# Second-half LayerNorm mean: chunk totals on GpSimd and a single ones-matmul, in place of eight accumulating matmuls beside the first FFN

A Trainium2 kernel in raw Bass, reviewed for correctness before it was run.

## The reference

~~~python
import math
import jax, jax.numpy as jnp
from jax import lax
import numpy as np
D_MODEL = 1024
BATCH = 1
SEQ = 1024
DEPTH = 2
N_A_LAYERS = DEPTH // 2
N_B_LAYERS = DEPTH - N_A_LAYERS
CONV_WIDTH = 31
N_HEADS = 8
HEAD_DIM = D_MODEL // N_HEADS // 2
V_DIM = 2 * HEAD_DIM
QK_WIDTH = N_HEADS * 2 * HEAD_DIM
V_WIDTH = N_HEADS * V_DIM
D_FF = -(-(8 * D_MODEL) // (3 * 256)) * 256
Q_BLOCK = 128
EPS = 1e-6
kernel_name = "yoco_conformer_diffattn_alibi"
def rmsnorm(x, g):
    x32 = x.astype(jnp.float32)
    y = x32 * lax.rsqrt(jnp.mean(x32 * x32, axis=-1, keepdims=True) + EPS)
    return (y * g.astype(jnp.float32)).astype(x.dtype)
def layernorm(x, g, b):
    x32 = x.astype(jnp.float32)
    mu = jnp.mean(x32, axis=-1, keepdims=True)
    xc = x32 - mu
    y = xc * lax.rsqrt(jnp.mean(xc * xc, axis=-1, keepdims=True) + EPS)
    return (y * g.astype(jnp.float32) + b.astype(jnp.float32)).astype(x.dtype)
def alibi_slopes():
    return jnp.asarray((2.0 ** (-8.0 * np.arange(1, N_HEADS + 1) / N_HEADS)).astype(np.float32))
def conformer_conv(h, pw1_w, pw1_b, dw_w, dw_b, ln_g, ln_b, pw2_w, pw2_b):
    u = h @ pw1_w + pw1_b
    a, gate = jnp.split(u, 2, axis=-1)
    u = a * jax.nn.sigmoid(gate)
    u = lax.conv_general_dilated(
        u, dw_w[:, None, :].astype(u.dtype), window_strides=(1,),
        padding=((CONV_WIDTH - 1, 0),),
        dimension_numbers=("NWC", "WIO", "NWC"),
        feature_group_count=D_MODEL) + dw_b
    u = jax.nn.silu(layernorm(u, ln_g, ln_b))
    return u @ pw2_w + pw2_b
def diff_attention(h, k, v, w_q, lam_q1, lam_k1, lam_q2, lam_k2, subln_g, w_o, lambda_init):
    B, S, _ = h.shape
    q = (h @ w_q).reshape(B, S, N_HEADS, 2, HEAD_DIM)
    lam = (jnp.exp(jnp.sum(lam_q1.astype(jnp.float32) * lam_k1.astype(jnp.float32)))
           - jnp.exp(jnp.sum(lam_q2.astype(jnp.float32) * lam_k2.astype(jnp.float32)))
           + lambda_init)
    slopes = alibi_slopes()
    scale = HEAD_DIM ** -0.5
    outs = []
    for i in range(S // Q_BLOCK):
        end = (i + 1) * Q_BLOCK
        q_blk = q[:, i * Q_BLOCK:end]
        k_pre = k[:, :end]
        v_pre = v[:, :end]
        s = jnp.einsum("bqhcd,bkhcd->bhcqk", q_blk, k_pre,
                       preferred_element_type=jnp.float32) * scale
        t_pos = i * Q_BLOCK + jnp.arange(Q_BLOCK)
        s_pos = jnp.arange(end)
        dist = (t_pos[:, None] - s_pos[None, :]).astype(jnp.float32)
        bias = jnp.where(dist >= 0, -slopes[:, None, None] * dist, -jnp.inf)
        p = jax.nn.softmax(s + bias[None, :, None], axis=-1)
        attn = p[:, :, 0] - lam * p[:, :, 1]
        outs.append(jnp.einsum("bhqk,bkhe->bqhe", attn.astype(v.dtype), v_pre))
    o = jnp.concatenate(outs, axis=1)
    o = rmsnorm(o, subln_g) * (1.0 - lambda_init)
    return o.reshape(B, S, V_WIDTH) @ w_o
def swiglu(h, w1, w3, w2):
    return (jax.nn.silu(h @ w1) * (h @ w3)) @ w2
def setup_inputs(seed: int = 0) -> dict:
    key = jax.random.key(seed)
    ks = iter(jax.random.split(key, 32))
    f32 = jnp.float32
    def nrm(shape, scale):
        return jax.random.normal(next(ks), shape, f32) * scale
    def gain(shape):
        return 1.0 + nrm(shape, 0.02)
    D = D_MODEL
    return {
        "x": nrm((BATCH, SEQ, D), 1.0),
        "conv_norm_g": gain((N_A_LAYERS, D)),
        "pw1_w": nrm((N_A_LAYERS, D, 2 * D), D ** -0.5),
        "pw1_b": nrm((N_A_LAYERS, 2 * D), 0.02),
        "dw_w": nrm((N_A_LAYERS, CONV_WIDTH, D), CONV_WIDTH ** -0.5),
        "dw_b": nrm((N_A_LAYERS, D), 0.02),
        "conv_ln_g": gain((N_A_LAYERS, D)),
        "conv_ln_b": nrm((N_A_LAYERS, D), 0.02),
        "pw2_w": nrm((N_A_LAYERS, D, D), D ** -0.5),
        "pw2_b": nrm((N_A_LAYERS, D), 0.02),
        "kv_norm_g": gain((D,)),
        "w_k": nrm((D, QK_WIDTH), D ** -0.5),
        "w_v": nrm((D, V_WIDTH), D ** -0.5),
        "attn_norm_g": gain((N_B_LAYERS, D)),
        "w_q": nrm((N_B_LAYERS, D, QK_WIDTH), D ** -0.5),
        "lambda_q1": nrm((N_B_LAYERS, HEAD_DIM), 0.1),
        "lambda_k1": nrm((N_B_LAYERS, HEAD_DIM), 0.1),
        "lambda_q2": nrm((N_B_LAYERS, HEAD_DIM), 0.1),
        "lambda_k2": nrm((N_B_LAYERS, HEAD_DIM), 0.1),
        "subln_g": gain((N_B_LAYERS, V_DIM)),
        "w_o": nrm((N_B_LAYERS, V_WIDTH, D), V_WIDTH ** -0.5),
        "ffn_norm_g": gain((DEPTH, D)),
        "ffn_w1": nrm((DEPTH, D, D_FF), D ** -0.5),
        "ffn_w3": nrm((DEPTH, D, D_FF), D ** -0.5),
        "ffn_w2": nrm((DEPTH, D_FF, D), D_FF ** -0.5),
        "final_norm_g": gain((D,)),
    }
def reference(x, conv_norm_g, pw1_w, pw1_b, dw_w, dw_b, conv_ln_g, conv_ln_b, pw2_w, pw2_b,
              kv_norm_g, w_k, w_v, attn_norm_g, w_q, lambda_q1, lambda_k1, lambda_q2, lambda_k2,
              subln_g, w_o, ffn_norm_g, ffn_w1, ffn_w3, ffn_w2, final_norm_g):
    B, S, _ = x.shape
    k = None
    v = None
    for layer in range(DEPTH):
        if layer < N_A_LAYERS:
            x = x + conformer_conv(rmsnorm(x, conv_norm_g[layer]), pw1_w[layer], pw1_b[layer],
                                   dw_w[layer], dw_b[layer], conv_ln_g[layer], conv_ln_b[layer],
                                   pw2_w[layer], pw2_b[layer])
        else:
            j = layer - N_A_LAYERS
            lambda_init = 0.8 - 0.6 * math.exp(-0.3 * layer)
            x = x + diff_attention(rmsnorm(x, attn_norm_g[j]), k, v, w_q[j],
                                   lambda_q1[j], lambda_k1[j], lambda_q2[j], lambda_k2[j],
                                   subln_g[j], w_o[j], lambda_init)
        x = x + swiglu(rmsnorm(x, ffn_norm_g[layer]), ffn_w1[layer], ffn_w3[layer], ffn_w2[layer])
        if layer == N_A_LAYERS - 1:
            kv_in = rmsnorm(x, kv_norm_g)
            k = (kv_in @ w_k).reshape(B, S, N_HEADS, 2, HEAD_DIM)
            v = (kv_in @ w_v).reshape(B, S, N_HEADS, V_DIM)
    return rmsnorm(x, final_norm_g)
_drawn_inputs = setup_inputs
def setup_inputs(seed=0):
    import zlib
    import numpy as np
    out = dict(_drawn_inputs(seed))
    spreads = {}
    factors = {'conv_norm_g': 3.462,
     'pw1_b': 2.898,
     'conv_ln_g': 2.968,
     'conv_ln_b': 3.198,
     'kv_norm_g': 4.477,
     'attn_norm_g': 6.401,
     'lambda_k2': 4.003,
     'subln_g': 6.205,
     'ffn_norm_g': 2.88,
     'final_norm_g': 2.812}
    for name, (base, spread) in spreads.items():
        noise = np.random.default_rng([zlib.crc32(name.encode()), seed]).standard_normal(out[name].shape)
        drawn = base * np.exp(spread * noise) if base else spread * noise
        out[name] = __import__('jax').numpy.asarray(drawn.astype(out[name].dtype))
    for name, factor in factors.items():
        out[name] = (out[name] * factor).astype(out[name].dtype)
    return out
~~~

## The kernel before

This version passed the check below.

Parts that the change does not touch are left out, as marked.

~~~python
import math
from contextlib import ExitStack
from dataclasses import dataclass
import concourse.bass as bass
from concourse import mybir
F32 = mybir.dt.float32
F32R = mybir.dt.float32r
F16 = mybir.dt.float16
ALU = mybir.AluOpType
ACT = mybir.ActivationFunctionType
AX_X = mybir.AxisListType.X
P = 128
D = 1024
T = 1024
HT = 512
KC = D // P
TB = T // P
F = 2816
FC = F // P
CW = 31
PAD = CW - 1
HEADS = 8
HD = 64
EPS = 1e-6
LAMBDA_INIT = 0.8 - 0.6 * math.exp(-0.3)
QK_SCALE = HD ** -0.5
Q_SHIFT = 2.0 ** -9
MASKED = -65504.0
RING = 4
LA, LB = 0, 1
@dataclass(frozen=True)
class Ffn:
    layer: int
# ... lines 34 to 73 left out
BEHIND = (5, 4)
AGAIN = PW1 + 2 * KC
# ... lines 76 to 80 left out
WO0 = ATT0 + 3 * HEADS
F1 = Ffn(1, (LA, LB), (4,), WO0 + KC + 1, F0B.result0 + F0B.results(), 2 * FC, 2 * FC, 6 * KC, True)
TAIL = F1.block0 + F1.blocks()
BLOCKS = TAIL
CHUNKS0 = F1.sizes[0]
UNITS = FC - CHUNKS0
PRODUCTS = 7
ALL_PRODUCTS = PRODUCTS * UNITS
USLOTS = 8
HC = KC // 2
A11, S2, A12, S1, S3, S4, A22 = range(PRODUCTS)
E_Q6, E_11, E_U4, E_22, E_U3, E_12, E_21 = range(1, 8)
READS = 7
UBANKS = (6, 7, 4, 5, 0, 1, 2, 3)
PAIRS = FC // 2
FIRST = (0, PAIRS, 1, PAIRS + 1)
D_11, D_12, D_S2, D_S1, D_S3, D_S4, D_22 = range(PRODUCTS)
STEPS_D = PRODUCTS * PAIRS
DOWN_BANKS = ((2, 3, 6, 7), (4, 5, 0, 1))
def each(*adds):
    return [(n, *add) for n in range(HC) for add in adds]
DOWN_ADDS = (each(("sum", (0, 0))), each(("product", (0, 0))),
             each(("product", "sum")) + each(("sum", (0, 1))), each(("product", (0, 1)), ("product", (1, 1))),
             each(("product", "sum")) + each(("sum", (1, 1))), each(("product", (0, 1))) + each(("sum", (1, 0))),
             each(("product", (1, 0))))
ADD_FROM = 4
T_1, T_2, T_3, T_4 = range(4)
HIDDEN_SUM = {D_22: T_4, D_S3: T_3, D_S2: T_2, D_S1: T_1}
RINGED = {D_12: (0, 1), D_S2: (1, 0), D_S1: (0, 0), D_S4: (0, 1), D_22: (1, 1)}
KEPT = {D_11: (0, 0), D_S2: (1, 1)}
SUMS_OF = {D_S2: 2, D_S1: 1, D_S4: 1}
DRING = 6
SUM_AHEAD = 2
GRING = 8
EARLY = 4
AHEAD = 8
# ... lines 117 to 119 left out
LOAD_STEPS = [d for d in range(STEPS_D) if d // PAIRS != D_S3]
LOAD_SEMS = 8
# ... lines 122 to 126 left out
HIDDEN_LOADS = [d for d in range(STEPS_D) if not from_tiles(d)]
# ... lines 128 to 143 left out
Y_BLOCKS = (4, 5, 6, 7, 0, 1, 2, 3)
PAIRS1 = ((0, LA), (0, LB), (1, LA), (2, LA), (1, LB), (2, LB), (3, LA), (4, LA), (3, LB), (5, LA), (6, LA), (7, LA),
          (6, LB), (7, LB), (5, LB), (4, LB))
RAW_FROM, RAW_TO = 2, 6
# ... lines 148 to 151 left out
SHARE = (12, 14, 14, 13, 13, 12, 12, 12)
SHARE_B = 14
TAP_BUFS = 3
LOW_AT = {(0, 9): 4, (0, 12): 5, (2, 15): 6, (4, 2): 10, (4, 8): 11, (4, 12): 12, (4, 16): 13, (5, 4): 14, (5, 9): 15}
GLU_AT = {(0, 5): (0, LB), (0, 18): (1, LA), (1, 14): (2, LA), (2, 12): (1, LB), (3, 15): (4, LA), (4, 7): (3, LB),
          (5, 12): (6, LA), (6, 5): (7, LA), (7, 6): (6, LB), (7, 16): (7, LB)}
JOIN_AT = {(1, 8): 0, (2, 8): 1, (3, 3): 2, (4, 5): 3, (5, 8): 4, (6, 6): 5, (7, 6): 6}
SQUARES_V, SQUARES_G = (3, 5, 7), (2, 4, 6)
# ... lines 160 to 173 left out
def results_through(b):
# ... lines 175 to 186 left out
    return F1.result0 + 2 * (b - F1.block0 + 1)
SUM_LN_A, SUM_F0A, SUM_LN_B, SUM_F0B, SUM_ATT_A, SUM_ATT_B, SUM_F1 = range(7)
ADDED_UP = (SUM_LN_A, SUM_F0A, SUM_LN_B, SUM_F0B, SUM_ATT_A, SUM_ATT_B, SUM_F1)
SUM_MATMULS = (1, 1, 1, 1, 1, 1, 2)
def square(v, k, hf=0):
    return v * KC + k if v < SUM_F1 else v * KC + 2 * k + hf
def sums_through(v, j):
    return sum(SUM_MATMULS[:v]) + j + 1
def adds_for(v):
    return len(SQUARES_V) if v == SUM_LN_A else KC - 1
def squares_added(v, k, hf=0):
    return sum(map(adds_for, ADDED_UP[:ADDED_UP.index(v)])) + (k if v < SUM_F1 else 2 * k - 1 + hf)
Y_TURN_AT = {(D_22, 5): 0, (D_22, 6): 1, (D_22, 7): 2, (D_22, 8): 3}
PARTED = (4, 5)
def y_behind(d):
    return Y_TURN_AT.get((d // PAIRS, d % PAIRS)) if d >= 0 else None
OP_PW1, OP_LN_A, OP_F0A, OP_LN_B, OP_F0B, OP_ATT, OP_F1 = 0, 2, 3, 4, 5, 6, 8
TAPS0 = 16
VEC_BEHIND = 3
LAST_X = 3 * P
BLOCKS_PER_CHUNK = 6
CONV_OPS = on_vector(LB, 0) + 2
JOIN_SLOT = 10
LAST_JOIN_AT, MEAN_LAG = KC * BLOCKS_PER_CHUNK + 2, 5
CENTRE_AT, SUM_AT, ROOT_AT, SCALE_AT, SPLIT_AT = 55, 56, 61, 62, 64
ATT_SPLIT_AT, ATT_ROOT_AT = 4, 14
FILL = [(1, 1, 1, 1), (2, 2, 0, 0), (2, 2, 1, 0), (2, 2, 1, 0), (2, 1, 2, 1), (2, 2, 2, 1), (3, 2, 2, 1), (4, 2, 2, 1)]
LAST_FILL = [(2, 2, 2, 1), (2, 2, 2, 1), (2, 2, 2, 1), (2, 2, 2, 1), (3, 2, 2, 1), (3, 2, 2, 1), (3, 2, 2, 1),
             (5, 2, 2, 2)]
LAST = HEADS - 1
OUT_LEAD = 3
ORDER = [(0, 2, 1, 3, 4, 5)] + [(0, 1, 2, 3, 4, 5)] * (HEADS - 2) + [(0, 2, 4, 1, 3, 5)]
RESULTS = [(n, LA) for n in range(4)] + [(n, LB) for n in range(4)] + [(n, hf) for n in range(4, KC) for hf in (LA, LB)]
STORED = HEADS - 2
OPERAND_AT = {(LAST - 1, 6): ((0, LA), (1, LA), (2, LA)),
              (LAST - 1, 7): ((3, LA), (4, LA), (5, LA), (6, LA)), (LAST, 0): ((0, LB), (1, LB), (2, LB)),
              (LAST, 1): ((3, LB), (4, LB), (5, LB)), (LAST, 3): ((6, LB),), (LAST, 7): ((7, LA),)}
WO_AT = {(LAST - 1, 6): 0, (LAST - 1, 7): 1, (LAST, 0): 2, (LAST, 1): 3}
def projected_through(h, m):
    return 6 * h + ORDER[h].index(m) + 1
def result_at(n, hf):
    return RESULTS.index((n, hf))
def fill_table(h):
    return LAST_FILL if h == LAST else FILL
def unit(h, u):
# ... lines 232 to 247 left out
OUT_UNITS = LAST * 2 * KC
OUT_DONE = sum(map(sum, LAST_FILL))
OPERAND_END = min(2 * KC, len(results_through_row(TB - 1)) + 3)
# ... lines 251 to 284 left out
BANK, BEFORE = plan()
OPERAND_TURN = {key[1:]: n for n, key in enumerate(k for k in BANK if k[0] == "b")}
SPLIT_TURN = {key: n for n, key in enumerate(k for k in BANK if k[0] in "wv")}
VECS = {}
# ... lines 289 to 292 left out
NVEC = sum(r for _, r in VECS.values())
DWR = CW * KC // 2
KB = 1024
X_AT = 0
S_AT = 32 * KB
G_AT = S_AT + 64 * KB
RAW_AT = G_AT + 48 * KB
W_AT = RAW_AT + 8 * KB
RSTD_AT = W_AT + 32 * KB
R_AT = RSTD_AT + 4 * KB
SMALL_AT = R_AT + 18 * KB
UP = PAD + HT
def trunk(nc, a, out):
    with ExitStack() as ctx:
# ... lines 307 to 309 left out
        def sem(name):
            return ctx.enter_context(nc.semaphore(name))
# ... lines 312 to 314 left out
        Sl = at("Sl", [P, 2, KC, HT], F32R, S_AT + 32 * KB)
        cvB = at("cvB", [P, KC, HT], F32, S_AT + 32 * KB)
        dkeep = [[at(f"dkeep0_{k}", [P, HC, P], F32, RAW_AT + 2 * k * KB if k < 4 else S_AT + 2 * (k - 4) * KB)
                  for k in range(PAIRS)],
# ... lines 319 to 324 left out
        xn = at("xn", [P, 4, D], F32, G_AT + 17 * KB)
        cvA = at("cvA", [P, KC, HT], F32, G_AT + 17 * KB)
        tmp = at("tmp", [P, 4, HT], F32, G_AT + 33 * KB)
        sq = at("sq", [P, 2, HT], F32, G_AT + 41 * KB)
        mu = at("mu", [P, HT], F32, G_AT + 45 * KB)
        G0h = at("G0h", [P, 8, HT], F32R, G_AT)
        G0l = at("G0l", [P, 8, HT], F32R, G_AT + 16 * KB)
# ... lines 332 to 358 left out
        g_dram = nc.dram_tensor("g_dram", (FC, 2, P, HT), F32, kind="Internal").ap()
        t_dram = nc.dram_tensor("t_dram", (4, PAIRS, P, HT), F32, kind="Internal").ap()
# ... lines 361 to 390 left out
        o_dram = nc.dram_tensor("o_dram", (HEADS, P, T), F32, kind="Internal").ap()
        ident = at("ident", [P, P], F32, SMALL_AT)
        ones = at("ones", [P, P], F32, SMALL_AT + 512)
        vec = at("vec", [P, NVEC], F32, SMALL_AT + 1024)
        small = at("small", [P, 48], F32, SMALL_AT + 1024 + 416)
# ... lines 396 to 411 left out
        ps = nc.alloc_psum_tensor("ps", [P, 8, HT], F32)
        def col(name, k=0):
            return vec[:, bass.ds(VECS[name][0] + k, 1)]
        def added_up(v):
            return cacc if v in (SUM_LN_A, SUM_LN_B) else mu
        def X(k, hf):
            return xT[:, 4 * hf:4 * hf + 4, k, :]
# ... lines 419 to 442 left out
        raw_ok = sem("raw_ok")
        w_hi = sem("w_hi")
        w_lo = sem("w_lo")
        mm = sem("mm")
        s_hi = sem("s_hi")
        s_lo = sem("s_lo")
        sq_ok = sem("sq_ok")
        acc_ok = sem("acc_ok")
        sum_mm = sem("sum_mm")
        std_ok = sem("std_ok")
        rstd_ok = sem("rstd_ok")
        sig_ok = sem("sig_ok")
        u_ok = sem("u_ok")
        zero_ok = sem("zero_ok")
        pad_ok = sem("pad_ok")
        conv_s = sem("conv_s")
        p_ok = sem("p_ok")
        cg_s = sem("cg_s")
        cg_ok = sem("cg_ok")
        cv_ok = sem("cv_ok")
        mean_mm = sem("mean_mm")
        mu_ok = sem("mu_ok")
        xc_ok = sem("xc_ok")
        ln_t = sem("ln_t")
        ln_y = sem("ln_y")
        x_ok = sem("x_ok")
        t1_ok = sem("t1_ok")
        t3_ok = sem("t3_ok")
        silu_ok = sem("silu_ok")
        g_ok = sem("g_ok")
        hid_hi = sem("hid_hi")
        hid_lo = sem("hid_lo")
        add_ok = sem("add_ok")
        bias_ok = sem("bias_ok")
        pj_mm = sem("pj_mm")
        pj_ev = sem("pj_ev")
        qk_hi = sem("qk_hi")
        qk_lo = sem("qk_lo")
        s_mm = sem("s_mm")
        s_ev = sem("s_ev")
        e_ok = sem("e_ok")
        att_s = sem("att_s")
        a_ok = sem("a_ok")
# ... lines 486 to 545 left out
        Q_R, K_R, V_R = range(3)
        SLOT = {Q_R: 0, K_R: 1, V_R: 3}
# ... lines 548 to 812 left out
        def _(pool):
            pool.memset(ident[:, :], 0.0).then_inc(consts, 1)
            pool.memset(ones[:, :], 1.0).then_inc(consts, 1)
            pool.memset(eps, EPS).then_inc(consts, 1)
            pool.wait_ge(consts, 1)
            pool.affine_select(out=ident[:, :], in_=ident[:, :], compare_op=ALU.not_equal, fill=1.0, base=0,
                               pattern=[[-1, P]], channel_multiplier=1).then_inc(consts, 1)
            pool.memset(upA[:, :, 0:PAD], 0.0).then_inc(zero_ok, 1)
            def att_passed(h, r):
                if h >= HEADS:
                    return
                b = att_block(h, r)
                pool.wait_ge(raw_in[b % 2], 16 * (b // 2 + 1))
                at0 = VECS["attn_norm_g" if r == Q_R else "kv_norm_g"][0]
                g = vec[:, at0:at0 + KC].unsqueeze(2).to_broadcast([P, KC, P])
                pool.tensor_tensor(raw[b % 2][:, :, :], raw[b % 2][:, :, :], g, ALU.mult).then_inc(raw_ok, 1)
            def chunk_sums(hf, n):
                o, second, products = (cvB[:, n, :], cgB[n % 2][:, :], tapB) if hf else \
                    (cvA[:, n, :], cg[n % 2][:, :], tap)
                for i in range(2, shared(hf, n)):
                    dst = second if i % 2 else o
                    pool.wait_ge(p_ok, products_before(hf, n) + i + 1)
                    if i >= 4:
                        pool.wait_ge(cg_s, sums_before(hf, n) + i - 3)
                    pool.tensor_tensor(dst, dst, products[:, tap_turn(hf, n, i) % TAP_BUFS, :], ALU.add) \
                        .then_inc(cg_s, 1)
                pool.wait_ge(cg_s, sums_before(hf, n) + shared(hf, n) - 2)
                pool.tensor_tensor(o, o, second, ALU.add).then_inc(cg_ok, 1)
            for n in range(KC):
                chunk_sums(LA, n)
            for m, n in enumerate(SQUARES_G):
                pool.wait_ge(sq_ok, n + 1)
                if m:
                    pool.wait_ge(cg_s, sums_before(LA, KC) + m)
                pool.tensor_tensor(ln_sq[1], ln_sq[1], ln_sq[n], ALU.add).then_inc(cg_s, 1)
            for n in range(KC):
                chunk_sums(LB, n)
            att_passed(0, Q_R)
            att_passed(0, K_R)
            pool.wait_ge(s_lo, OP_F0B * KC)
            bt = bias[:, :]
            pool.iota(sc1[:, :], pattern=[[1, T]], base=-(T - P), channel_multiplier=-1,
                      allow_small_or_imprecise_dtypes=True).then_inc(bias_ok, 1)
            pool.wait_ge(bias_ok, 1)
            pool.tensor_scalar(bt, sc1[:, :], Q_SHIFT / QK_SCALE, 0.0, ALU.mult, ALU.add).then_inc(bias_ok, 1)
            def head_bias(h):
                if h:
                    pool.wait_ge(s_ev, 2 * TB * h)
                    pool.wait_ge(bias_ok, 2 * h + 2)
                pool.tensor_scalar(bt, bt, 0.5, 0.0, ALU.mult, ALU.add).then_inc(bias_ok, 1)
                pool.wait_ge(bias_ok, 2 * h + 3)
                pool.affine_select(out=bias[:, T - P:T], in_=bias[:, T - P:T], compare_op=ALU.is_ge, fill=MASKED,
                                   base=0, pattern=[[-1, P]], channel_multiplier=1).then_inc(bias_ok, 1)
            pool.wait_ge(bias_ok, 2)
            att_passed(0, V_R)
            head_bias(0)
            att_passed(1, Q_R)
            att_passed(1, K_R)
            for h in range(HEADS):
# ... lines 872 to 877 left out
        def _(act):
            def squares(v, n, src, ready, value, hf=0):
# ... lines 880 to 890 left out
                else:
                    dst = buf[:, j % 2, :]
                    if j >= 2:
                        act.wait_ge(sum_mm, sums_through(v, j - 2))
                act.activation(dst if len(src.shape) == 2 else by_block(dst), src, ACT.Square).then_inc(sq_ok, 1)
            def root(n, hf, v, j=0, bank=5):
                act.wait_ge(sum_mm, sums_through(v, j))
                act.activation(rstd[:, hf, :], ps[:, bank, :], ACT.Sqrt, bias=eps, scale=1.0 / D).then_inc(std_ok, 1)
            def hi(b):
# ... lines 900 to 946 left out
            def taps(n, i0, i1, hf=LA):
                o, second, products, up = (cvB, cgB, tapB, upB) if hf else (cvA, cg, tap, upA)
                for i in range(i0, i1):
                    j = on_vector(hf, n) + i
# ... lines 951 to 1017 left out
            taps(4, 7, 10)
            hi(14)
            taps(4, 10, SHARE[4])
            pad(5)
            hi(15)
            taps(5, 0, 3)
            gate(6, LA)
            taps(5, 3, SHARE[5])
            pad(6)
            taps(6, 0, 4)
            gate(7, LA)
            taps(6, 4, 9)
            pad(7)
            taps(6, 9, SHARE[6])
            gate(6, LB)
            taps(7, 0, 5)
            hi(16)
            hi(17)
            taps(7, 5, SHARE[7])
            gate(7, LB)
            def mean_b():
                act.wait_ge(mean_mm, 2 * KC)
                act.activation(mu[:, :], ps[:, 4, :], ACT.Copy, scale=1.0 / D).then_inc(mu_ok, 1)
            def ln_square(n):
                squares(SUM_LN_B, n, cvB[:, n, :], xc_ok, KC + n + 1)
            def ln_split(hf, n):
                c = (cvB if hf else cvA)[:, n, :]
                act.wait_ge(ln_t, KC * hf + n + 1)
                act.activation(c, c, ACT.Silu, bias=col("conv_ln_b", n),
                               scale=col("conv_ln_g", n) if hf else minus_g[:, n:n + 1]).then_inc(ln_y, 1)
                act.wait_ge(ln_y, KC * hf + n + 1)
                act.activation(Sh[:, LA, n, :], c, ACT.Copy).then_inc(s_hi, 1)
            act.activation(spare, eps, ACT.Sqrt)
            for n in range(KC):
                act.wait_ge(xc_ok, n + 1)
                if n == 7:
                    act.wait_ge(acc_ok, 1)
                act.activation(ln_sq[n], cvA[:, n, :], ACT.Square).then_inc(sq_ok, 1)
            hi(again_block(4))
            root(0, LA, SUM_LN_A)
            hi(again_block(4) + 1)
            for n in range(KC):
                ln_split(LA, n)
# ... lines 1061 to 1064 left out
            for n in range(KC):
                hi(PW2A + n + 2)
                act.wait_ge(x_ok, n + 1)
                act.activation(by_block(Sh[:, LB, n, :]), X(n, LA), ACT.Copy,
                               scale=col("ffn_norm_g", n)).then_inc(s_hi, 1)
                squares(SUM_F0A, n, X(n, LA), x_ok, n + 1)
            hi(F0A.block0 + 2)
            act.activation(spare, eps, ACT.Sqrt)
            root(1, LA, SUM_F0A)
            def ffn(f, beside):
                for i, (g, what, c, b) in enumerate(f.order()):
# ... lines 1076 to 1087 left out
            def beside_f0a(i):
                if i < KC * BLOCKS_PER_CHUNK:
                    n, part = divmod(i, BLOCKS_PER_CHUNK)
                    taps(n, SHARE_B * part // BLOCKS_PER_CHUNK, SHARE_B * (part + 1) // BLOCKS_PER_CHUNK, LB)
                if i == CENTRE_AT:
                    mean_b()
# ... lines 1094 to 1259 left out
            for j in range(len(results_through_row(TB - 1)), 2 * KC):
                if j == OPERAND_END and not operand_done:
                    operand_high(LAST, LB)
                    operand_done = True
                if RESULTS[j][1]:
                    wo_split(RESULTS[j][0] + 4)
# ... lines 1266 to 1399 left out
        def _(dve):
# ... lines 1401 to 1407 left out
            def add_square(v, n, hf=0):
                to, buf, j = (added_up(v)[:, :], sq, n - 1) if v < SUM_F1 else (acc1[:, hf, :], sq1, hf)
                dve.wait_ge(sq_ok, square(v, n, hf) + 1)
                if n > 1:
                    dve.wait_ge(acc_ok, squares_added(v, n - 1, hf))
                dve.tensor_tensor(to, to, buf[:, j % 2, :], ALU.add).then_inc(acc_ok, 1)
            def recip(n, hf):
                dve.wait_ge(std_ok, n + 1)
# ... lines 1416 to 1442 left out
            def glu(n, hf):
# ... lines 1444 to 1446 left out
                dve.scalar_tensor_tensor((upB if hf else upA)[:, n, PAD:UP], ps[:, 2 * (q % 2) + 1, :], col("pw1_b", n),
                                         tmp[:, q % 2, :], ALU.add, ALU.mult).then_inc(u_ok, 1)
            def conv(hf, n, i):
                up = upB if hf else upA
                w, before = on_vector(hf, n), vector_before(hf, n)
                part = parts[hf][n % 2]
                if i == w:
                    dve.wait_ge(conv_s, before + w)
                    dve.tensor_tensor(part, part, ps[:, 7, :], ALU.add).then_inc(conv_s, 1)
                    return
                dst = ps[:, 6 + i % 2, :]
# ... lines 1458 to 1460 left out
                if i == 0:
# ... lines 1462 to 1467 left out
                    else:
                        dve.wait_ge(s_lo, 2 * KC)
                    dve.tensor_scalar(dst, src, wj, col("dw_b", n), ALU.mult, ALU.add).then_inc(conv_s, 1)
                elif i == 1:
                    dve.tensor_scalar(dst, src, wj, None, ALU.mult).then_inc(conv_s, 1)
                else:
                    dve.wait_ge(conv_s, before + i - 1)
                    last = i == (w - 1) // 2 * 2
                    if last and n >= 2:
                        dve.wait_ge(cv_ok, KC * hf + n - 1)
                    dve.scalar_tensor_tensor(part if last else dst, src, wj, dst, ALU.mult, ALU.add).then_inc(conv_s, 1)
            def join(n, hf=LA):
                o = (cvB if hf else cvA)[:, n, :]
                dve.wait_ge(conv_s, vector_before(hf, n) + on_vector(hf, n) + 1)
                dve.wait_ge(cg_ok, KC * hf + n + 1)
                dve.tensor_tensor(o, o, parts[hf][n % 2], ALU.add).then_inc(cv_ok, 1)
            lo(2)
            lo(3)
            dve.wait_ge(lam_in, 16 * 4)
            dve.tensor_tensor(lpair[:, :, :], lamv[:, 0:4:2, :], lamv[:, 1:4:2, :], ALU.mult).then_inc(lam_s, 1)
            dve.wait_ge(lam_s, 1)
            dve.tensor_reduce(lsum, lpair[:, :, :], AX_X, ALU.add).then_inc(lam_s, 1)
            dve.wait_ge(vec_ev, 3)
            dve.tensor_scalar(sub_g, col("subln_g"), 1.0 - LAMBDA_INIT, None, ALU.mult).then_inc(lam_s, 1)
# ... lines 1492 to 1494 left out
            for n in range(KC):
# ... lines 1496 to 1503 left out
                for i in range(on_vector(LA, n) + 1):
                    if (n, i) == (1, 0):
                        dve.wait_ge(lam_e, 1)
                        dve.tensor_tensor(neg_lam, lexp[:, 1:2], lexp[:, 0:1], ALU.subtract).then_inc(lam_s, 1)
                        dve.wait_ge(lam_s, 5)
                        dve.tensor_scalar(neg_lam, neg_lam, -LAMBDA_INIT, None, ALU.add).then_inc(lam_s, 1)
                    if (n, i) in LOW_AT:
                        lo(LOW_AT[n, i])
# ... lines 1512 to 1519 left out
            def centre(hf, n):
                if hf:
                    dve.tensor_tensor(cvB[:, n, :], cvB[:, n, :], mu[:, :], ALU.subtract).then_inc(xc_ok, 1)
                    return
                dve.scalar_tensor_tensor(cvA[:, n, :], ps[:, 4, :], 1.0 / D, cvA[:, n, :],
                                         ALU.mult, ALU.subtract).then_inc(xc_ok, 1)
            def ln_scale(hf, n):
                c = (cvB if hf else cvA)[:, n, :]
                dve.wait_ge(xc_ok, KC * hf + n + 1)
                dve.tensor_tensor(c, c, rstd[:, hf, :], ALU.mult).then_inc(ln_t, 1)
            def ln_low(hf, n):
                dve.wait_ge(s_hi, ((OP_LN_B if hf else OP_LN_A)) * KC + n + 1)
                dve.tensor_tensor(Sl[:, LA, n, :], (cvB if hf else cvA)[:, n, :], Sh[:, LA, n, :].bitcast(F32),
                                  ALU.subtract).then_inc(s_lo, 1)
            def add_ln_square(n):
                m = SQUARES_V.index(n)
                dve.wait_ge(sq_ok, n + 1)
                if m:
                    dve.wait_ge(acc_ok, m)
                dve.tensor_tensor(ln_sq[0], ln_sq[0], ln_sq[n], ALU.add).then_inc(acc_ok, 1)
            dve.wait_ge(mean_mm, KC)
            dve.wait_ge(cv_ok, KC)
            for n in range(KC):
                centre(LA, n)
# ... lines 1544 to 1559 left out
            def pw2_out(hf, n):
                r = (F0A.result0 if hf == LA else F0B.result0) - KC + n
                dve.wait_ge(mm, r + 1)
                dve.scalar_tensor_tensor(X(n, hf), by_block(ps[:, n % 4 + (0 if hf else 4), :]), col("pw2_b", n), X(n, hf),
                                         ALU.add, ALU.add).then_inc(x_ok, 1)
            def operand_low(op, hf, n, gain=None, to=None):
                at_half = hf if to is None else to
# ... lines 1567 to 1587 left out
            def ffn(f, beside):
# ... lines 1589 to 1594 left out
                for i, (g, what, c, b) in enumerate(f.order()):
                    if f is F0A and i < KC * BLOCKS_PER_CHUNK:
                        taps_b(i)
                    if left is not None:
# ... lines 1599 to 1604 left out
                    for j, hf in enumerate(f.halves):
# ... lines 1606 to 1626 left out
                        elif what == "w2":
                            dve.wait_ge(mm, f.result0 + r + 1)
                            dve.tensor_tensor(X(c, hf), by_block(ps[:, bank, :]), X(c, hf), ALU.add).then_inc(add_ok, 1)
            def beside_f0a(i):
                if i == LAST_JOIN_AT:
                    join(KC - 1, LB)
                if i == 0:
                    recip(1, LA)
                    dve.wait_ge(rstd_ok, 2)
                if i == CENTRE_AT:
                    dve.wait_ge(mu_ok, 1)
                    dve.wait_ge(cv_ok, 2 * KC)
                if CENTRE_AT <= i < CENTRE_AT + 4:
                    for n in range(2 * (i - CENTRE_AT), 2 * (i - CENTRE_AT) + 2):
# ... lines 1641 to 1705 left out
            def score_rows(t, c):
# ... lines 1707 to 1713 left out
                dve.tensor_tensor_reduce(sc1[:, 0:w] if c else sc0[:, t % 2, 0:w],
                                         flat(ps[:, 2 + 2 * c:4 + 2 * c, :])[:, 0:w], bias[:, b0:b0 + w],
                                         -QK_SCALE / Q_SHIFT, 3e38, ALU.add, ALU.min, negmax[:, m:m + 1]).then_inc(s_ev, 1)
            def att_weights(t):
                w = (t % TB + 1) * P
# ... lines 1719 to 1725 left out
                dve.wait_ge(att_s, 2 * t + 2)
                dve.scalar_tensor_tensor(p0, sc1[:, 0:w], rlam, p0, ALU.mult, ALU.add).then_inc(a_ok, 1)
            def v_low(h, n):
                key = "v", h, n
# ... lines 1730 to 1755 left out
            def add_out(j):
                n, hf = RESULTS[j] if j < 2 * KC else ((j - 2 * KC) // 2, j % 2)
                dve.wait_ge(wo_mm, j + 1)
                if j >= 2 * KC:
                    dve.wait_ge(wo_ev, result_at(n, hf) + 1)
                dve.tensor_tensor(X(n, hf), by_block(ps[:, wo_bank(j), :]), X(n, hf), ALU.add).then_inc(wo_ev, 1)
            def evacuate(h, i, part):
                for u in units(h, i, part):
# ... lines 1764 to 1826 left out
            for j in range(len(results_through_row(TB - 1)), 2 * KC):
                if j == OPERAND_END:
                    operand_low_part(LAST, LB)
                    operand_done = True
                add_out(j)
                if RESULTS[j][1]:
# ... lines 1833 to 1886 left out
            def weight_sums_first(u):
                for r in range(2):
                    dve.wait_ge(u_in[r], 16 * (r + 1) * (u + 1))
                s1 = up_slot(u, S1)
                dve.tensor_tensor(s1, raw[1][:, 0:HC, :], raw[1][:, HC:KC, :], ALU.add).then_inc(u_sum, 1)
                dve.wait_ge(u_sum, 4 * u + 1)
                dve.tensor_tensor(s2v[:, :, :], s1, raw[0][:, 0:HC, :], ALU.subtract).then_inc(u_sum, 1)
# ... lines 1894 to 1914 left out
            def read(u, j, reads, to, other):
                dve.wait_ge(up_mm, PRODUCTS * u + j + 1)
                dve.tensor_tensor(to, ps[:, ubank(PRODUCTS * u + j), :], other, ALU.add).then_inc(u_ev, 1)
                dve.wait_ge(u_ev, READS * u + reads)
            def result_of(u, i, j, reads, other, hf):
# ... lines 1920 to 1957 left out
            def down_sums(d):
# ... lines 1959 to 1968 left out
                else:
                    dve.wait_ge(dw_sum, weight_sums(D_S2 * PAIRS + k))
                    dve.tensor_tensor(w, w, two, ALU.add if p == D_S1 else ALU.subtract).then_inc(dw_sum, 1)
            def down_low(d):
                dve.wait_ge(dw_hi, d + 1)
# ... lines 1974 to 2022 left out
            def down_adds(p, i0, i1):
                done = adds_through(p - 1) if p else 0
                for i in range(i0, min(i1, len(DOWN_ADDS[p]))):
# ... lines 2026 to 2033 left out
                    if to == "sum":
                        dve.tensor_tensor(usum[:, n, :], src, usum[:, n, :], ALU.add).then_inc(dx_ok, 1)
                    else:
                        x = X(HC * to[0] + n, to[1])
                        dve.tensor_tensor(x, by_block(src), x, ALU.add).then_inc(dx_ok, 1)
            def y_row(t):
                dve.wait_ge(ysd_ok, t + 1)
# ... lines 2041 to 2066 left out
        def _(pe):
# ... lines 2068 to 2104 left out
            def pw1_results(n, hf, beside=None):
                ready = s_ready(hf * KC) if n == 0 else None
                for what in range(2):
                    if n == 0:
                        free, value = s_lo, KC * hf + 1 + what
                    else:
                        free, value = (u_ok if what else sig_ok), pair(n, hf) - 1
                    b = (again_block(n) if hf == LB and n in BEHIND else gate_block(n)) + what
                    dense(b, 2 * (pair(n, hf) % 2) + what, Sh[:, hf], Sl[:, hf], KC, free, value, ready)
                    ready = beside
                    yield what
            def x_raw(q0):
                for q in range(q0, q0 + 2):
                    hf, k = q // KC, q % KC
                    if q < 2:
                        pe.wait_ge(s_lo, 2 * KC)
                    else:
                        pe.wait_ge(xr_ev, q - 1)
                    for t in range(4):
                        ins = transpose(ps[:, 4 + q % 2, t * P:(t + 1) * P], xrow[:, 4 * hf + t, k * P:(k + 1) * P])
                    ins.then_inc(xr_t, 1)
            def mean(hf, n):
                pe.wait_ge(cv_ok, KC * hf + n + 1)
                if n == 0 and hf == LA:
                    pe.wait_ge(xr_ev, 2 * KC)
                pe.matmul(ps[:, 4, :], ones[:, :], (cvB if hf else cvA)[:, n, :], start=n == 0,
                          stop=n == KC - 1).then_inc(mean_mm, 1)
            def sum_up(v, hf=0, bank=5):
                pe.wait_ge(acc_ok, squares_added(v, KC - 1, hf))
                pe.wait_ge(std_ok, v)
                pe.matmul(ps[:, bank, :], ones[:, :], added_up(v)[:, :] if v < SUM_F1 else acc1[:, hf, :], start=True,
                          stop=True).then_inc(sum_mm, 1)
            pw1_pair(0, LA)
            for k in range(KC):
                if k < 4:
                    pe.wait_ge(s_lo, KC)
                    pe.wait_ge(xn_ok, TB)
                else:
                    pe.wait_ge(s_lo, KC + k - 3)
                for t in range(4):
                    ins = transpose(ps[:, 4 + k % 4, t * P:(t + 1) * P], xn[:, t, k * P:(k + 1) * P])
                ins.then_inc(xn_t, 1)
            pw1_pair(0, LB)
            for p in range(RAW_FROM, RAW_TO):
                for what in pw1_results(*PAIRS1[p]):
                    x_raw(4 * (p - RAW_FROM) + 2 * what)
            for n, hf in PAIRS1[RAW_TO:pair(6, LB)]:
                pw1_pair(n, hf)
            for n in range(5):
                mean(LA, n)
            pw1_pair(6, LB)
            mean(LA, 5)
            pw1_pair(7, LB)
            for n in range(6, KC):
                mean(LA, n)
            def ln_sum_beside(k):
                if k == 5:
                    pe.wait_ge(acc_ok, len(SQUARES_V))
                    pe.matmul(ps[:, 5, :], ones[:, :], ln_sq[0], start=True, stop=False)
                    pe.wait_ge(cg_s, sums_before(LA, KC) + len(SQUARES_G))
                    pe.matmul(ps[:, 5, :], ones[:, :], ln_sq[1], start=False, stop=True).then_inc(sum_mm, 1)
            for _ in pw1_results(5, LB, ln_sum_beside):
                pass
            pw1_pair(4, LB)
            for n in range(KC):
                free, value = ((xc_ok, KC), (std_ok, 1), (cv_ok, KC), (cv_ok, KC))[n] if n < 4 else (x_ok, n - 3)
                dense(PW2A + n, 4 + n % 4, Sh[:, LA], Sl[:, LA], KC, free, value, s_ready(OP_LN_A * KC) if n == 0 else None)
            def freed(f, r, first):
                ring = 6 if f.nh == 2 else 4
                if r < ring:
                    return first(r)
                r -= ring
                for g, what, c, b in f.order():
                    j = r - (b - f.block0) * f.nh
                    if 0 <= j < f.nh:
                        if what == "w1":
# ... lines 2181 to 2205 left out
                    if f.nh == 2 and b < TAIL - 1:
                        both(f, op, first, i, g, what, c, b)
                        beside(i)
                        continue
                    for j, hf in enumerate(f.halves):
                        r = f.result(b, j)
                        bank = r % 6 if f.nh == 2 else r % 4
                        free, value = freed(f, r, first)
                        if what != "w2":
                            def ready(k):
                                pe.wait_ge(s_lo, op * KC + f.nh * k + j + 1)
                            at_half = hf if f is F1 else LB
                            dense(b, bank, Sh[:, at_half], Sl[:, at_half], KC, free, value, ready if i == 0 else None)
                        else:
                            def ready(k):
                                pe.wait_ge(hid_lo, f.hidden(g, k, j) + 1)
                            dense(b, bank, G0h, G0l, f.sizes[g], free, value, ready if c == 0 else None)
                    beside(i)
            def beside_f0a(i):
                if i == 0:
                    sum_up(SUM_F0A)
                for n in range(KC):
                    if i == BLOCKS_PER_CHUNK * (n + 1) + MEAN_LAG:
                        mean(LB, n)
                if i == SUM_AT + 4:
                    sum_up(SUM_LN_B)
            ffn(F0A, OP_F0A, lambda r: (u_ok, 2 * KC), beside_f0a)
            for n in range(KC):
                free, value = (add_ok, 3 * KC - 4 + n + 1) if n < 4 else (x_ok, KC + n - 3)
                dense(PW2B + n, n % 4, Sh[:, LA], Sl[:, LA], KC, free, value, s_ready(OP_LN_B * KC) if n == 0 else None)
            def beside_f0b(i):
                if i == 0:
                    sum_up(SUM_F0B)
                if i == ATT_SPLIT_AT + KC:
                    sum_up(SUM_ATT_A)
            ffn(F0B, OP_F0B, lambda r: (x_ok, 2 * KC - 4 + r + 1), beside_f0b)
            def bank_free(key):
                b = BEFORE[key]
                if b is None:
                    pe.wait_ge(add_ok, 6 * KC)
                elif b[0] == "p":
                    pe.wait_ge(pj_ev, projected_through(b[1], b[2]))
                elif b[0] == "y":
                    pe.wait_ge(orow_ok, 2 * b[1] + b[2] + 1)
                elif b[0] == "b":
# ... lines 2251 to 2268 left out
            def scores(t):
# ... lines 2270 to 2273 left out
                for n0 in range(0, (i + 1) * P, HT):
                    n1 = min((i + 1) * P, n0 + HT)
                    for c in range(2):
# ... lines 2277 to 2279 left out
                        ins = product(ps[:, 2 + 2 * c + n0 // HT, 0:n1 - n0], Qh[cp, qs], Ql[cp, qs],
                                      Kh[cp, n0:n1], Kl[cp, n0:n1], True, True)
                        if n1 == (i + 1) * P:
                            ins.then_inc(s_mm, 1)
# ... lines 2284 to 2348 left out
            def out_last(j):
# ... lines 2350 to 2354 left out
                product(ps[:, wo_bank(j), :], Wh[0][:, n, :], Wl[0][:, n, :], Sh[:, hf, k, :], Sl[:, hf, k, :],
                        True, True).then_inc(wo_mm, 1)
            def fill(h, i, part):
                for u in units(h, i, part):
# ... lines 2359 to 2504 left out
_INS = ["x", "conv_norm_g", "pw1_w", "pw1_b", "dw_w", "dw_b", "conv_ln_g", "conv_ln_b", "pw2_w", "pw2_b", "kv_norm_g",
        "w_k", "w_v", "attn_norm_g", "w_q", "lambda_q1", "lambda_k1", "lambda_q2", "lambda_k2", "subln_g", "w_o",
        "ffn_norm_g", "ffn_w1", "ffn_w3", "ffn_w2", "final_norm_g"]
def kernel(**inputs):
# ... lines 2509 to 2514 left out
    for name in _INS:
        v = _np.ascontiguousarray(inputs[name])
        arrays[f"in_{name}_dram"] = v
        args[name] = nc.dram_tensor(f"in_{name}_dram", v.shape, _mybir.dt.from_np(v.dtype), kind="ExternalInput").ap()
    out = nc.dram_tensor("out_0_dram", (1, T, D), F32, kind="ExternalOutput").ap()
# ... lines 2520 to 2523 left out
~~~

## The change

The mean over channels of the second half's convolution output was built by eight fp32 ones-matmuls accumulated in PSUM bank 4, one after each chunk's join. The change has GpSimd add the eight finished `cvB` chunks into `mu` while it works on the later chunks. TensorE then needs one ones-matmul over the total. The scaled copy back into `mu` by ScalarE and the centring on VectorE stay as they were, and TensorE loses seven fp32 matmuls beside F0A.

~~~diff
--- before.py
+++ after.py
@@ -206,9 +206,9 @@
 LAST_X = 3 * P
 BLOCKS_PER_CHUNK = 6
 CONV_OPS = on_vector(LB, 0) + 2
 JOIN_SLOT = 10
-LAST_JOIN_AT, MEAN_LAG = KC * BLOCKS_PER_CHUNK + 2, 5
+LAST_JOIN_AT, MEAN_AT = KC * BLOCKS_PER_CHUNK + 2, KC * BLOCKS_PER_CHUNK + 5
 CENTRE_AT, SUM_AT, ROOT_AT, SCALE_AT, SPLIT_AT = 55, 56, 61, 62, 64
 ATT_SPLIT_AT, ATT_ROOT_AT = 4, 14
 FILL = [(1, 1, 1, 1), (2, 2, 0, 0), (2, 2, 1, 0), (2, 2, 1, 0), (2, 1, 2, 1), (2, 2, 2, 1), (3, 2, 2, 1), (4, 2, 2, 1)]
 LAST_FILL = [(2, 2, 2, 1), (2, 2, 2, 1), (2, 2, 2, 1), (2, 2, 2, 1), (3, 2, 2, 1), (3, 2, 2, 1), (3, 2, 2, 1),
@@ -460,8 +460,9 @@
         cg_s = sem("cg_s")
         cg_ok = sem("cg_ok")
         cv_ok = sem("cv_ok")
         mean_mm = sem("mean_mm")
+        tot_ok = sem("tot_ok")
         mu_ok = sem("mu_ok")
         xc_ok = sem("xc_ok")
         ln_t = sem("ln_t")
         ln_y = sem("ln_y")
@@ -844,10 +845,21 @@
                 pool.wait_ge(sq_ok, n + 1)
                 if m:
                     pool.wait_ge(cg_s, sums_before(LA, KC) + m)
                 pool.tensor_tensor(ln_sq[1], ln_sq[1], ln_sq[n], ALU.add).then_inc(cg_s, 1)
+            def chunk_total(n):
+                pool.wait_ge(cv_ok, KC + n + 1)
+                if n == 1:
+                    pool.wait_ge(sum_mm, sums_through(SUM_F0A, 0))
+                    pool.tensor_tensor(mu[:, :], cvB[:, 0, :], cvB[:, 1, :], ALU.add).then_inc(tot_ok, 1)
+                else:
+                    pool.wait_ge(tot_ok, n - 1)
+                    pool.tensor_tensor(mu[:, :], mu[:, :], cvB[:, n, :], ALU.add).then_inc(tot_ok, 1)
             for n in range(KC):
                 chunk_sums(LB, n)
+                if n >= 2:
+                    chunk_total(n - 1)
+            chunk_total(KC - 1)
             att_passed(0, Q_R)
             att_passed(0, K_R)
             pool.wait_ge(s_lo, OP_F0B * KC)
             bt = bias[:, :]
@@ -1035,9 +1047,9 @@
             hi(17)
             taps(7, 5, SHARE[7])
             gate(7, LB)
             def mean_b():
-                act.wait_ge(mean_mm, 2 * KC)
+                act.wait_ge(mean_mm, KC + 1)
                 act.activation(mu[:, :], ps[:, 4, :], ACT.Copy, scale=1.0 / D).then_inc(mu_ok, 1)
             def ln_square(n):
                 squares(SUM_LN_B, n, cvB[:, n, :], xc_ok, KC + n + 1)
             def ln_split(hf, n):
@@ -2122,14 +2134,16 @@
                         pe.wait_ge(xr_ev, q - 1)
                     for t in range(4):
                         ins = transpose(ps[:, 4 + q % 2, t * P:(t + 1) * P], xrow[:, 4 * hf + t, k * P:(k + 1) * P])
                     ins.then_inc(xr_t, 1)
-            def mean(hf, n):
-                pe.wait_ge(cv_ok, KC * hf + n + 1)
-                if n == 0 and hf == LA:
+            def mean(n):
+                pe.wait_ge(cv_ok, n + 1)
+                if n == 0:
                     pe.wait_ge(xr_ev, 2 * KC)
-                pe.matmul(ps[:, 4, :], ones[:, :], (cvB if hf else cvA)[:, n, :], start=n == 0,
-                          stop=n == KC - 1).then_inc(mean_mm, 1)
+                pe.matmul(ps[:, 4, :], ones[:, :], cvA[:, n, :], start=n == 0, stop=n == KC - 1).then_inc(mean_mm, 1)
+            def mean_of_total():
+                pe.wait_ge(tot_ok, KC - 1)
+                pe.matmul(ps[:, 4, :], ones[:, :], mu[:, :], start=True, stop=True).then_inc(mean_mm, 1)
             def sum_up(v, hf=0, bank=5):
                 pe.wait_ge(acc_ok, squares_added(v, KC - 1, hf))
                 pe.wait_ge(std_ok, v)
                 pe.matmul(ps[:, bank, :], ones[:, :], added_up(v)[:, :] if v < SUM_F1 else acc1[:, hf, :], start=True,
@@ -2150,14 +2164,14 @@
                     x_raw(4 * (p - RAW_FROM) + 2 * what)
             for n, hf in PAIRS1[RAW_TO:pair(6, LB)]:
                 pw1_pair(n, hf)
             for n in range(5):
-                mean(LA, n)
+                mean(n)
             pw1_pair(6, LB)
-            mean(LA, 5)
+            mean(5)
             pw1_pair(7, LB)
             for n in range(6, KC):
-                mean(LA, n)
+                mean(n)
             def ln_sum_beside(k):
                 if k == 5:
                     pe.wait_ge(acc_ok, len(SQUARES_V))
                     pe.matmul(ps[:, 5, :], ones[:, :], ln_sq[0], start=True, stop=False)
@@ -2223,11 +2237,10 @@
                     beside(i)
             def beside_f0a(i):
                 if i == 0:
                     sum_up(SUM_F0A)
-                for n in range(KC):
-                    if i == BLOCKS_PER_CHUNK * (n + 1) + MEAN_LAG:
-                        mean(LB, n)
+                if i == MEAN_AT:
+                    mean_of_total()
                 if i == SUM_AT + 4:
                     sum_up(SUM_LN_B)
             ffn(F0A, OP_F0A, lambda r: (u_ok, 2 * KC), beside_f0a)
             for n in range(KC):
~~~

## The check

The check is the build for the chip, then a run in the instruction-level simulator with its race detector on. The run must end, and the outputs must be finite and agree with the reference within bounds. The ways it can end:

A. it passes
B. a data race: two accesses to the same memory (SBUF, PSUM or DRAM) that nothing orders, a PSUM bank conflict among them
C. a semaphore race: a wait that different increments can meet, or an increment or clear that is not ordered with a wait and can change what the wait sees
D. deadlock or hang: instructions wait on each other for ever, whether the build finds the cycle, the simulator stops, or the run times out
E. NaN or inf turns up in an output or on the way
F. wrong values: finite, but they differ from the reference by more than the check allows
G. a read of memory that was never written or still holds another tile's data, or an access out of bounds
H. the build refuses the kernel: no space, an operand or instruction that the hardware rules do not allow, or a check of the builder such as low-precision accumulation
I. the chip stops the program with an error

## The review, before the run

**`mu`, the reused buffer.** From the F0A sum to the centring of the second half it carries three contents in turn.
- First it holds the F0A sum of squares. ScalarE and VectorE write it, and `sum_up(SUM_F0A)` reads it once VectorE's `acc_ok` count is reached. GpSimd's first write follows `pool.wait_ge(sum_mm, sums_through(SUM_F0A, 0))`. The value is 1 + 0 + 1 = 2. `sum_mm` gets 1 from the LN_A matmul and 2 from F0A, so the wait means that the read is over.
- Next it holds the running total. Each later add waits `tot_ok >= n - 1`, which is exactly the previous add.
- Last it holds the mean. ScalarE overwrites `mu` after `mean_mm >= KC + 1`, which the matmul that reads the total raises. VectorE's `centre(LB, n)` follows `mu_ok`.

All three handovers are ordered.

**Counts.** `chunk_total` runs for n = 1 to 6 inside the loop (at chunks 2 to 7) and for 7 after it. That gives seven increments, and `mean_of_total` waits for `KC - 1` = 7. `mean_mm` gets 8 from the first half and 1 from the second, against waits of `KC` and `KC + 1`. Each of these semaphores is raised by one engine only.

**`cvB`.** `chunk_total(n)` waits `cv_ok >= KC + n + 1`, so join n of the second half is complete. For n = 1 the wait covers joins 0 and 1. The next in-place write is `centre(LB, n)` at step 55, behind `mu_ok`, `mean_mm` and `tot_ok` = 7, so every GpSimd read has ended.

**PSUM bank 4.** F0A has one half and uses `r % 4`, banks 0 to 3; the sums use bank 5, and the conv uses 6 and 7. Bank 4 was last read by `pw2_out(LA, 4)` on VectorE. That precedes the second-half joins in VectorE's program, and the order reaches TensorE through `cv_ok`, GpSimd and `tot_ok`. The matmul has `start=True, stop=True`, so no stale written-bits or old sums enter.

**Deadlock.** This is the new coupling: GpSimd now stalls between chunks.
- After `chunk_sums(LB, n)` it waits for join n-1. That join needs `cg_ok` for chunk n-1, already raised, and VectorE's own conv operations.
- `JOIN_SLOT` 10 of 19 slots suggests that the join comes around F0A step 6n + 3.
- While GpSimd waits, ScalarE can be blocked at the earliest in the taps of chunk n + 1, at step 6n + 6. It has then already supplied what VectorE needs for step 6n + 3.
- TensorE first waits at step 53. The last join is at step 50 (`LAST_JOIN_AT`), and ScalarE's and VectorE's need for the mean starts at 55.
- GpSimd's attention work now follows the last total, and nothing before step 53 needs it.

No cycle appears.

**Shapes and dtypes.** All GpSimd operands are `[P, HT]` fp32 in SBUF. The matmul is ones `[128,128]` by `[128,512]` fp32, as `sum_up` already does with `mu`. The output fills one bank.

**Numerics.** Seven fp32 adds come before the cross-partition sum. Only the summation order changes, and the scale stays 1/D.

**Initialisation.** The first total overwrites `mu` with `cvB[0] + cvB[1]`, so nothing old is accumulated.

**Names.** `mean` loses its half argument at every visible call, and `MEAN_LAG` goes together with its visible use.

**Least trust.** The allocations in the omitted lines deserve it. `mu` used to be idle from the F0A sum until step 55; it is now live from about step 15. If `tapB` (6 KB) or `cgB` (4 KB) lay over G_AT + 45 to 47 KB, GpSimd would trample products in flight. `G0h`/`G0l` end at 32 KB, `tmp` at 41 KB and `sq` at 45 KB, so every visible live tile is clear of it. Separate names for the second-half tap buffers suggest another place, and `Sh[:, LA]`, idle at that time, has 16 KB. An unseen wait for `mean_mm` above 9 would hang, but the visible consumers are all updated.

Chances: A 88, B 5, C 1, D 3, E 0.5, F 1, G 0.5, H 0.7, I 0.3.

Forecast: A.

## The result

The version passed the check. It also gave the right result on a Trainium2 chip.

## Which parts matter

Each of these was run through the same check:

- the change without its part at lines 848 to 850 (from `for n in range(KC):`) of the kernel before: deadlocked ("DeadlockException: Deadlock detected! / simulate(): machine quiescent with 16 timeline(s) still parked — deadlock: /   core 0 I-13527: parked on DeviceAcquire { device: Engine { engine: PE, component: WAIT_STAGE }, role: OTHER, parts: DeviceParts { mask: 65535, mode: 0 } }")
- the change without its part at lines 1039 to 1039 (from `act.wait_ge(mean_mm, 2 * KC)`) of the kernel before: deadlocked ("DeadlockException: Deadlock detected! / simulate(): machine quiescent with 13 timeline(s) still parked — deadlock: /   core 0 I-13654: parked on SemWait { wait: SyncWait { sync_type: semaphore, id: 126, ant_name: Some("w_lo"), wait_mode: sem_ge_imm, wait_value: Some(87), wait_reg: None }, receive_overhead_ns: 12 }")

## Why

The change swaps eight matmuls on finished chunks for a running total on GpSimd and one matmul. It needs the total to be complete when read, `mu` to be free for each of its three uses from the F0A sum to the centring, and GpSimd's new stalls to close no cycle, besides the orders on `cvB` and bank 4 below.

**The total's count.** `chunk_total` runs for 1 to 6 inside the loop (`if n >= 2:` at n = 2 to 7) and for 7 after it. That is seven increments of `tot_ok`, and TensorE waits `pe.wait_ge(tot_ok, KC - 1)`, which is 7.

The first leave-one-out run decides that these increments are needed. In code order the waiter is TensorE in `mean_of_total()` at F0A step 53. The increments it needs would come from GpSimd after its `chunk_sums(LB, n)` calls. With that part gone `tot_ok` stays 0, and the run deadlocked with an instruction parked on PE's `WAIT_STAGE`. A wait of 8 would starve the same way, and a wait of 6 would let the matmul read `mu` beside the last add. Neither was run.

**The matmul count.** `mean_mm` gets 8 from `mean(n)` and 1 from `mean_of_total()`, so 9 in all. The second run kept `act.wait_ge(mean_mm, 2 * KC)`, which is 16, and deadlocked. In code order, ScalarE stops in `mean_b()` at step 55, before it raises `mu_ok`. VectorE stops at the same step at `dve.wait_ge(mu_ok, 1)`. The printed waiter, on `w_lo` at 87, fits TensorE starved of low weight parts behind that. That link is inferred, because the waits on `w_lo` are in omitted lines.

**`mu`.**
- GpSimd's first write waits `pool.wait_ge(sum_mm, sums_through(SUM_F0A, 0))`, the value 2, so the F0A sum has been read.
- A second path appears to order it too. VectorE's `recip(1, LA)` at step 0 waits for `std_ok`, which follows that matmul, and the joins come later. Dropping the `sum_mm` wait might therefore have broken nothing (not run).
- ScalarE's overwrite follows `act.wait_ge(mean_mm, KC + 1)`, after the matmul has read the total.

**`cvB`.** Each total waits `pool.wait_ge(cv_ok, KC + n + 1)`, so join n is done. The next in-place write, `centre(LB, n)`, lies behind `mu_ok`, `mean_mm` and all seven totals.

**Bank 4.** `mean_of_total()` does not wait on the bank's last reader, `pw2_out(LA, 4)`. VectorE runs that read before the second-half joins, and the order reaches TensorE through `cv_ok`, GpSimd and `tot_ok`. `start=True, stop=True` removes any dependence on older sums.

**The one-chunk lag.** After `chunk_sums(LB, n)` GpSimd waits for join n-1, at about VectorE step 6n + 3. ScalarE has by then finished the taps of chunk n, and GpSimd's stall can hold it at the earliest in those of chunk n + 1, from step 6n + 6 on. Calling `chunk_total(n)` without the lag would wait for a join at about 6n + 9. That might close a cycle through ScalarE (not run).

**Not settled.** The step of each join rests on `taps_b`, and ScalarE's waits on the body of `taps`; both are omitted. Whether anything lies over `mu` while the total is live rests on omitted allocations. There the pass, with the race detector on, is the evidence. No run shows a gain in time.

## On a chip

The version also gave the right result on a Trainium2 chip, which bears out its values there too. Nothing shown gives a time on either; the GPSIMD Engine Reference of the Trainium skill measures a two-input add at about twice VectorE's time, so whether the seven adds stay hidden beside the FFN is open.

## The review in hindsight

The forecast was right. The deciding step was the deadlock paragraph: it took the stall the change adds on GpSimd, found the join it waits for (n-1, not n), and compared VectorE's step 6n + 3 with the earliest step at which ScalarE could be held, 6n + 6.

The counts, 7 for `tot_ok` and 8 + 1 for `mean_mm`, were worked out as numbers. The passing run shows that the waits of 7 and 9 are met. The leave-one-out runs show that the totals and the new wait are needed: without the totals, or with the old wait of 16, the kernel deadlocks.

The review also found that bank 4 has no direct wait on its last reader and traced the order through `cv_ok`, GpSimd and `tot_ok`. It rightly put the least trust in what may lie over `mu`: the place of `mu` is printed, but the allocations of `tapB` and `cgB` are among the omitted lines. No real flaw stands out.

## What to carry to other kernels

When a reduction moves to another engine and the number of matmuls changes, recount every semaphore those matmuls raise and update each consumer; here one wait left at 16 against 9 increments deadlocked the kernel. When an engine gains a wait in the middle of its program, list what it feeds and check that the awaited event needs nothing that lies behind the point where those consumers stall. When a buffer takes on another use, write down its contents in turn and name the wait behind each handover.
